# Reordering the block-0 to block-1 hand-over across ScalarE, VectorE and TensorE, and moving the first convolution tap to VectorE for later blocks

A Trainium2 kernel in raw Bass, reviewed for correctness before it was run.

## The reference

~~~python
import jax, jax.numpy as jnp
from jax import lax
import numpy as np
D_MODEL = 1024
BATCH = 1
SEQ = 2048
DEPTH = 1
DEC_BATCH = 1
DEC_SEQ = 64
PAST_LEN = 4096
CHUNK = 64
D_MIX = D_MODEL
ATTN_HEADS = 8
ATTN_KV_HEADS = 2
HEAD_DIM = 64
ATTN_GROUP = ATTN_HEADS // ATTN_KV_HEADS
ATTN_DIM = ATTN_HEADS * HEAD_DIM
KV_DIM = ATTN_KV_HEADS * HEAD_DIM
WINDOW = 128
GLA_HEADS = 4
GLA_DK = 32
GLA_DV = 64
GLA_KDIM = GLA_HEADS * GLA_DK
GLA_VDIM = GLA_HEADS * GLA_DV
GLA_LOWRANK = 16
GLA_TAU = 16.0
CONV_DIM = D_MIX - ATTN_DIM - GLA_VDIM
CONV_WIDTH = 31
NORM_EPS = 1e-6
NEG_INF = -1e30
IN_SPLITS = (ATTN_DIM, KV_DIM, KV_DIM, ATTN_DIM,
             GLA_KDIM, GLA_KDIM, GLA_VDIM, GLA_VDIM, GLA_LOWRANK,
             CONV_DIM, CONV_DIM, CONV_DIM)
IN_COLS = 2832
kernel_name = 'hybrid_streaming_encoder_step'
def rmsnorm(x, g):
    xf = x.astype(jnp.float32)
    xf = xf * lax.rsqrt(jnp.mean(xf * xf, axis=-1, keepdims=True) + NORM_EPS)
    return (xf * g.astype(jnp.float32)).astype(x.dtype)
def layernorm(x, g, b):
    xf = x.astype(jnp.float32)
    mu = jnp.mean(xf, axis=-1, keepdims=True)
    var = jnp.mean(jnp.square(xf - mu), axis=-1, keepdims=True)
    y = (xf - mu) * lax.rsqrt(var + NORM_EPS) * g.astype(jnp.float32) + b.astype(jnp.float32)
    return y.astype(x.dtype)
def alibi_slopes():
    h = jnp.arange(1, ATTN_HEADS + 1, dtype=jnp.float32)
    return jnp.exp2(-8.0 * h / ATTN_HEADS)
def band_attention(q, k_all, v_all, sinks, q_pos0):
    B, L = q.shape[0], q.shape[1]
    C = min(CHUNK, L)
    N = L // C
    band = WINDOW + C
    idx = (jnp.arange(N) * C)[:, None] + jnp.arange(band)[None, :]
    kb = k_all[:, idx].astype(jnp.float32)
    vb = v_all[:, idx].astype(jnp.float32)
    qb = q.astype(jnp.float32).reshape(B, N, C, ATTN_KV_HEADS, ATTN_GROUP, HEAD_DIM)
    q_pos = q_pos0 + jnp.arange(L).reshape(N, C)
    k_pos = q_pos0 - WINDOW + idx
    valid = k_pos >= 0
    s = jnp.einsum('bnqhgd,bnkhd->bnhgqk', qb, kb) * (HEAD_DIM ** -0.5)
    dist = jnp.abs(q_pos[:, :, None] - k_pos[:, None, :]).astype(jnp.float32)
    slopes = alibi_slopes().reshape(ATTN_KV_HEADS, ATTN_GROUP)
    s = s - slopes[None, None, :, :, None, None] * dist[None, :, None, None, :, :]
    s = jnp.where(valid[None, :, None, None, None, :], s, NEG_INF)
    sink = sinks.astype(jnp.float32).reshape(ATTN_KV_HEADS, ATTN_GROUP)[None, None, :, :, None, None]
    m = jnp.maximum(jnp.max(s, axis=-1, keepdims=True), sink)
    p = jnp.exp(s - m)
    w = p / (jnp.sum(p, axis=-1, keepdims=True) + jnp.exp(sink - m))
    o = jnp.einsum('bnhgqk,bnkhd->bnqhgd', w, vb)
    return o.reshape(B, L, ATTN_DIM).astype(q.dtype)
def gla_chunked(q, k, v, log_a, s0):
    B, L, H, _ = q.shape
    DV = v.shape[-1]
    C = min(CHUNK, L)
    N = L // C
    def to_blocks(t):
        return t.astype(jnp.float32).reshape(B, N, C, H, t.shape[-1]).swapaxes(0, 1)
    causal = jnp.tril(jnp.ones((C, C), dtype=bool))
    def step(S, inp):
        qc, kc, vc, gc = inp
        b = jnp.cumsum(gc, axis=1)
        b_last = b[:, -1:]
        q_t = qc * jnp.exp(b)
        k_t = kc * jnp.exp(-b)
        A = jnp.where(causal, jnp.einsum('bthd,bshd->bhts', q_t, k_t), 0.0)
        o = jnp.einsum('bhts,bshv->bthv', A, vc) + jnp.einsum('bthd,bhdv->bthv', q_t, S)
        k_end = kc * jnp.exp(b_last - b)
        S = jnp.exp(b_last[:, 0])[..., None] * S + jnp.einsum('bshd,bshv->bhdv', k_end, vc)
        return S, o
    S, o = lax.scan(step, s0.astype(jnp.float32), (to_blocks(q), to_blocks(k), to_blocks(v), to_blocks(log_a)))
    o = o.swapaxes(0, 1).reshape(B, L, H, DV)
    return o.astype(v.dtype), S
def mixer_layer(x, q_pos0, k_hist, v_hist, gla_s0, conv_hist,
                norm_g, w_in, q_g, k_g, sinks, gla_w_up, gla_b, gla_g,
                conv_w, conv_b, ln_g, ln_b, w_pw, b_pw, w_out):
    B, L, _ = x.shape
    h = rmsnorm(x, norm_g)
    proj = h @ w_in
    offsets = [int(o) for o in np.cumsum(IN_SPLITS)[:-1]]
    aq, ak, av, ag, gq, gk, gv, gg, glr, cv, cgl, cg = jnp.split(proj, offsets, axis=-1)
    q = rmsnorm(aq.reshape(B, L, ATTN_HEADS, HEAD_DIM), q_g)
    k = rmsnorm(ak.reshape(B, L, ATTN_KV_HEADS, HEAD_DIM), k_g)
    v = av.reshape(B, L, ATTN_KV_HEADS, HEAD_DIM)
    k_all = jnp.concatenate([k_hist.astype(k.dtype), k], axis=1)
    v_all = jnp.concatenate([v_hist.astype(v.dtype), v], axis=1)
    y_attn = band_attention(q, k_all, v_all, sinks, q_pos0) * jax.nn.silu(ag)
    new_k = k_all[:, -WINDOW:]
    new_v = v_all[:, -WINDOW:]
    log_a = jax.nn.log_sigmoid((glr @ gla_w_up + gla_b).astype(jnp.float32)) / GLA_TAU
    o, s_fin = gla_chunked(gq.reshape(B, L, GLA_HEADS, GLA_DK) * (GLA_DK ** -0.5),
                           gk.reshape(B, L, GLA_HEADS, GLA_DK),
                           gv.reshape(B, L, GLA_HEADS, GLA_DV),
                           log_a.reshape(B, L, GLA_HEADS, GLA_DK), gla_s0)
    y_gla = rmsnorm(o, gla_g).reshape(B, L, GLA_VDIM) * jax.nn.silu(gg)
    u = cv * jax.nn.sigmoid(cgl)
    u_all = jnp.concatenate([conv_hist.astype(u.dtype), u], axis=1)
    c = lax.conv_general_dilated(u_all, conv_w[:, None, :].astype(u_all.dtype), window_strides=(1,),
                                 padding='VALID', dimension_numbers=('NWC', 'WIO', 'NWC'),
                                 feature_group_count=CONV_DIM) + conv_b
    c = jax.nn.silu(layernorm(c, ln_g, ln_b)) @ w_pw + b_pw
    y_conv = c * jax.nn.silu(cg)
    new_conv = u_all[:, -(CONV_WIDTH - 1):]
    y = jnp.concatenate([y_attn, y_gla.astype(y_attn.dtype), y_conv.astype(y_attn.dtype)], axis=-1) @ w_out
    return x + y.astype(x.dtype), new_k, new_v, s_fin, new_conv
def setup_inputs(seed: int = 0) -> dict:
    key = jax.random.key(seed)
    ks = jax.random.split(key, 24)
    f32 = jnp.float32
    nrm = lambda k, shape, scale: jax.random.normal(k, shape, f32) * scale
    win_rows = min(WINDOW, PAST_LEN)
    return {
        'x_prompt': nrm(ks[0], (BATCH, SEQ, D_MODEL), 1.0),
        'x_sample': nrm(ks[1], (DEC_BATCH, DEC_SEQ, D_MODEL), 1.0),
        'cache_k': nrm(ks[2], (DEPTH, DEC_BATCH, win_rows, ATTN_KV_HEADS, HEAD_DIM), 1.0),
        'cache_v': nrm(ks[3], (DEPTH, DEC_BATCH, win_rows, ATTN_KV_HEADS, HEAD_DIM), 0.5),
        'state_gla': nrm(ks[4], (DEPTH, DEC_BATCH, GLA_HEADS, GLA_DK, GLA_DV), 0.5),
        'state_conv': nrm(ks[5], (DEPTH, DEC_BATCH, CONV_WIDTH - 1, CONV_DIM), 0.5),
        'norm_gain': 1.0 + nrm(ks[6], (DEPTH, D_MODEL), 0.05),
        'w_in': nrm(ks[7], (DEPTH, D_MODEL, IN_COLS), D_MODEL ** -0.5),
        'q_norm_gain': 1.0 + nrm(ks[8], (DEPTH, HEAD_DIM), 0.05),
        'k_norm_gain': 1.0 + nrm(ks[9], (DEPTH, HEAD_DIM), 0.05),
        'attn_sinks': nrm(ks[10], (DEPTH, ATTN_HEADS), 0.5),
        'gla_w_gate_up': nrm(ks[11], (DEPTH, GLA_LOWRANK, GLA_KDIM), GLA_LOWRANK ** -0.5),
        'gla_b_gate': nrm(ks[12], (DEPTH, GLA_KDIM), 0.1),
        'gla_norm_gain': 1.0 + nrm(ks[13], (DEPTH, GLA_DV), 0.05),
        'conv_w': nrm(ks[14], (DEPTH, CONV_WIDTH, CONV_DIM), CONV_WIDTH ** -0.5),
        'conv_b': nrm(ks[15], (DEPTH, CONV_DIM), 0.02),
        'conv_ln_gain': 1.0 + nrm(ks[16], (DEPTH, CONV_DIM), 0.05),
        'conv_ln_bias': nrm(ks[17], (DEPTH, CONV_DIM), 0.02),
        'conv_w_pw': nrm(ks[18], (DEPTH, CONV_DIM, CONV_DIM), CONV_DIM ** -0.5),
        'conv_b_pw': nrm(ks[19], (DEPTH, CONV_DIM), 0.02),
        'w_out': nrm(ks[20], (DEPTH, D_MIX, D_MODEL), D_MIX ** -0.5),
    }
def reference(x_prompt, x_sample, cache_k, cache_v, state_gla, state_conv,
              norm_gain, w_in, q_norm_gain, k_norm_gain, attn_sinks,
              gla_w_gate_up, gla_b_gate, gla_norm_gain,
              conv_w, conv_b, conv_ln_gain, conv_ln_bias, conv_w_pw, conv_b_pw, w_out):
    bp = x_prompt.shape[0]
    zk = jnp.zeros((bp, WINDOW, ATTN_KV_HEADS, HEAD_DIM), x_prompt.dtype)
    zs = jnp.zeros((bp, GLA_HEADS, GLA_DK, GLA_DV), jnp.float32)
    zc = jnp.zeros((bp, CONV_WIDTH - 1, CONV_DIM), x_prompt.dtype)
    yp, ys = x_prompt, x_sample
    pk, pv, ps, pc, sk, sv, ss, sc = [], [], [], [], [], [], [], []
    for l in range(DEPTH):
        params = (norm_gain[l], w_in[l], q_norm_gain[l], k_norm_gain[l], attn_sinks[l],
                  gla_w_gate_up[l], gla_b_gate[l], gla_norm_gain[l],
                  conv_w[l], conv_b[l], conv_ln_gain[l], conv_ln_bias[l], conv_w_pw[l], conv_b_pw[l], w_out[l])
        yp, a, b, c, d = mixer_layer(yp, 0, zk, zk, zs, zc, *params)
        pk.append(a); pv.append(b); ps.append(c); pc.append(d)
        ys, a, b, c, d = mixer_layer(ys, PAST_LEN, cache_k[l], cache_v[l], state_gla[l], state_conv[l], *params)
        sk.append(a); sv.append(b); ss.append(c); sc.append(d)
    return (yp, ys, jnp.stack(pk), jnp.stack(pv), jnp.stack(ps), jnp.stack(pc),
            jnp.stack(sk), jnp.stack(sv), jnp.stack(ss), jnp.stack(sc))
_drawn_inputs = setup_inputs
def setup_inputs(seed=0):
    import zlib
    import numpy as np
    out = dict(_drawn_inputs(seed))
    spreads = {}
    factors = {'q_norm_gain': 23.857,
     'attn_sinks': 57.84,
     'gla_norm_gain': 3.987,
     'conv_b': 8.0,
     'conv_ln_gain': 5.26,
     'conv_ln_bias': 28.061,
     'conv_b_pw': 8.0}
    for name, (base, spread) in spreads.items():
        noise = np.random.default_rng([zlib.crc32(name.encode()), seed]).standard_normal(out[name].shape)
        drawn = base * np.exp(spread * noise) if base else spread * noise
        out[name] = __import__('jax').numpy.asarray(drawn.astype(out[name].dtype))
    for name, factor in factors.items():
        out[name] = (out[name] * factor).astype(out[name].dtype)
    return out
~~~

## The kernel before

This version passed the check below.

Parts that the change does not touch are left out, as marked.

~~~python
from contextlib import ExitStack
import numpy as np
import concourse.bass as bass
from concourse import mybir
ALU = mybir.AluOpType
ACT = mybir.ActivationFunctionType
AX = mybir.AxisListType
F32 = mybir.dt.float32
F32R = mybir.dt.float32r
BF16 = mybir.dt.bfloat16
U16 = mybir.dt.uint16
U32 = mybir.dt.uint32
P = 128
D = 1024
KT = D // P
SEQ = 2048
DEC = 64
CHUNK = 64
TILES = SEQ // P + 1
LAST = TILES - 1
HEADS, KVH, HD = 8, 2, 64
GROUP = HEADS // KVH
GH, GK, GV, LR = 4, 32, 64, 16
CW = 31
HIST = CW - 1
CD = 256
CJ = CD // P
EPS = 1e-6
NEG = -1e30
ATT = HEADS * HD
PAIRS = HEADS // 2
BAND = 3 * CHUNK
AQ, AKV, AG = (0, 512), (512, 256), (768, 512)
GQK, GVC, GGC, GLR = (1280, 256), (1536, 256), (1792, 256), (2048, 16)
CV, CGL, CG = (2064, 256), (2320, 256), (2576, 256)
CHUNKS_A = [[AQ], [AKV], [AG]]
CHUNKS_B = [[CGL, CV], [GLR, GVC], [GGC, CG], [GQK]]
WIDTH_A = [sum(w for _, w in c) for c in CHUNKS_A]
WIDTH_B = [sum(w for _, w in c) for c in CHUNKS_B]
NB = SEQ // 256
WIDE = 256 + DEC
END = NB
CONV = (0, 3, 16, 18, 22, 30, 33, 36, 40, 42, 45, 48)
CONV_END = (0, 4, 24, 28, 34, 48, 52, 56, 62, 62, 62, 62)
U0, U1 = HIST, HIST + 256 + HIST
UB = U1 + DEC
STAGES = 4
STAGE_AT = (0, 512, 1280, 1792)
P_DVE, P_ACT = (0, 1, 2, 4, 6), (3, 5, 7)
INS = ["x_prompt", "x_sample", "cache_k", "cache_v", "state_gla", "state_conv", "norm_gain", "w_in",
       "q_norm_gain", "k_norm_gain", "attn_sinks", "gla_w_gate_up", "gla_b_gate", "gla_norm_gain",
       "conv_w", "conv_b", "conv_ln_gain", "conv_ln_bias", "conv_w_pw", "conv_b_pw", "w_out"]
OUTS = [(1, SEQ, D), (1, DEC, D), (1, 1, P, KVH, HD), (1, 1, P, KVH, HD), (1, 1, GH, GK, GV), (P, CJ, HIST),
        (1, 1, P, KVH, HD), (1, 1, P, KVH, HD), (1, 1, GH, GK, GV), (P, CJ, HIST)]
PARAMS, N_PARAMS = {}, 0
# ... lines 56 to 77 left out
def groups(b):
    if b < 0 or b >= NB:
        return []
    return [(0, 0, 256, (0, 1)), (1, 256, DEC, (2,))] if b == 0 else [(b + 1, 0, 256, (0, 1))]
def groups_before(b):
    return 0 if b <= 0 else b + 1
def tiles(b):
# ... lines 85 to 100 left out
SLOT = slots()
# ... lines 102 to 113 left out
ORDER = banks()
BANK = {s: n % 3 for n, s in enumerate(ORDER)}
# ... lines 116 to 126 left out
W_OUT = KT * sum(WIDTH_B[:3])
W_COLS = W_OUT + 4 * D
def build(nc, ins, consts, x_T, outs):
# ... lines 130 to 132 left out
    xs = nc.dram_tensor("x_normed_scratch", (TILES, P, KT, P), F32, kind="Internal").ap()
    yp, ys, pk_o, pv_o, ps_o, pc_o, sk_o, sv_o, ss_o, sc_o = outs
    es = ExitStack()
    def sb(name, shape, dt=F32, ctx=es):
        return ctx.enter_context(nc.sbuf_tensor(name, shape, dt))
    def sem(name):
        return es.enter_context(nc.semaphore(name))
    with es:
# ... lines 141 to 167 left out
        half = ea.enter_context(nc.sbuf_tensor("half", [P, 832], F32))
# ... lines 169 to 257 left out
        T = [es.enter_context(nc.psum_tensor(f"T{i}", [P, 512], F32)) for i in range(3)]
        J = [es.enter_context(nc.psum_tensor(f"J{i}", [P, 512], F32)) for i in range(3)]
        S = [es.enter_context(nc.psum_tensor(f"S{i}", [P, 512], F32)) for i in range(2)]
# ... lines 261 to 283 left out
        A, B = Pass("a", CHUNKS_A, (0, 1, 2)), Pass("b", CHUNKS_B, (0, 1, 2, 3))
# ... lines 285 to 322 left out
        oT_psum, yg_ready, yg_hi, yg_lo = sem("gla_oT_psum"), sem("gla_y_ready"), sem("gla_y_hi"), sem("gla_y_lo")
        th_ready, u_ready, hist_ready, conv_step = (sem("tanh_ready"), sem("u_ready"), sem("hist_ready"),
                                                   sem("conv_step"))
        gate_raw, gate_mul, gate_done = sem("gate_raw_ready"), sem("gate_multiplied"), sem("gate_ready_b")
        cT_psum, bn_step, ln_mean, ln_r, cn_ready = (sem("cT_psum"), sem("ln_step"), sem("ln_mean"), sem("ln_rinv"),
                                                    sem("conv_normed"))
        cnT_psum, cl_ready, cth_ready, cs_ready = (sem("cnT_psum"), sem("ln_affine_ready"), sem("conv_tanh"),
                                                  sem("conv_silu"))
        pw_psum, yc_ready, yc_hi, yc_lo = sem("pw_psum"), sem("conv_y_ready"), sem("conv_y_hi"), sem("conv_y_lo")
        N_CONSTS_A, N_CONSTS_B = 16 * 5, 2 * 16
# ... lines 333 to 382 left out
                                                   ALU.subtract).then_inc(ps.wlo, 1)
                else:
                    nc.vector.tensor_tensor(lo, src, f(hi), ALU.subtract).then_inc(ps.wlo, 1)
        def x_rows(src_p, src_s, t, cols=slice(0, D)):
            if t.fixed and t.n == LAST:
                return src_s[0, 0:DEC, cols], DEC
            return src_p[0, bass.ds(t.n * P, P), cols], P
        def tokens(t):
            return DEC if t.n == LAST else P
        def taken(t, c):
            return A.taken[c], t.n + (2 if t.n == LAST else 1)
        def chunks_of(t):
            return (0,) if t.n == LAST else (0, 1)
        def own_units(t, units):
            return [u for u in units if u % 2 in chunks_of(t)]
        def y_low_at(at):
            return WIDE + (at + DEC) % WIDE
        def x_slot(ps, t):
            return t.par if ps is A else 1 - t.par
        def load_x_tokens(t):
            need(nc.sync, x_squared, t.n)
            src, rows = x_rows(io["x_prompt"], io["x_sample"], t)
            nc.sync.dma_start(xtok[0:rows, :], src).then_inc(x_token, 16)
            if t.n == LAST:
                nc.sync.dma_start(xtok[DEC:P, :], src).then_inc(x_token, 16)
        def load_x(t):
            need(nc.sync, x_stored[t.par], 16 * t.half)
            src, rows = (xT_s[:, :, :], DEC) if t.n == LAST else (xT_p[t.n], P)
            nc.sync.dma_start(xraw[t.par][:, :, 0:rows], src).then_inc(A.x_loaded[t.par], 16)
        def load_x_half(i):
            ks = half_of_k(i)
# ... lines 414 to 434 left out
        def pair_cols(b, i):
            return slice(i * P, i * P + (DEC if i == 2 else P))
        def split_pair_hi(b, i):
            if b == 0 and i < 2:
                nc.scalar.wait_ge(A.x_loaded[i], 16 * ((TILES + 1 - i) // 2 + 1))
# ... lines 440 to 444 left out
            nc.scalar.activation(xbh[:, :, cols], raw_pair(b)[:, :, cols], ACT.Copy).then_inc(xb_hi, 1)
        def split_pair_lo(b, i):
            nc.vector.wait_ge(xb_hi, tile_no(b, i) + 1)
            cols = pair_cols(b, i)
# ... lines 449 to 871 left out
        def _(act):
            act.wait_ge(first_consts, 16)
            def glu_tanh(b, j):
                n = SLOT["cgl", b, j]
                act.wait_ge(slot_done, n + 1)
                need(act, u_ready, 2 * b + j)
                nc.scalar.activation(th[:, 0:width(b)], bank_of("cgl", b, j)[:, 0:width(b)], ACT.Tanh, scale=0.5).then_inc(
                    th_ready, 1)
            def body_a(t):
# ... lines 881 to 1033 left out
            def take_v(b, i):
# ... lines 1035 to 1041 left out
                nc.scalar.activation(gvt[dst, i, :], bank_of("gv", b, i)[src, LR:LR + 256], ACT.Copy).then_inc(gv_taken, 1)
            def first_tap(b):
                frames = UB - HIST if b == 0 else 256
                act.wait_ge(params_ready, 2 + CJ * b)
                act.wait_ge(u_ready, 2 * b + 2)
                act.wait_ge(hist_ready, b + 1)
                need(act, cT_psum, groups_before(b))
                for j in range(CJ):
                    nc.scalar.activation(acc[:, j, 0:frames], ub[b % 2][:, j, 0:frames], ACT.Identity,
                                         scale=cwh[:, j, 0:1], bias=convp[:, 0, j:j + 1]).then_inc(params_ready, 1)
            def take_gate(b, n):
                at, w = 4 * b + n, width(b)
# ... lines 1054 to 1057 left out
                if n < 2:
                    need(act, yg_ready, groups_before(b))
                else:
                    need(act, yc_ready, groups_before(b - 1))
                nc.scalar.activation(graw[n % 2][:, 0:w], bank_of("gg" if n < 2 else "cg", b, n % 2)[:, 0:w], ACT.Copy)
                nc.scalar.activation(dst, bank_of("gg" if n < 2 else "cg", b, n % 2)[:, 0:w], ACT.Tanh, scale=0.5).then_inc(gate_raw, 1)
# ... lines 1064 to 1098 left out
            def conv_silu(g):
# ... lines 1100 to 1103 left out
                act.wait_ge(cnT_psum, gi + 1)
                need(act, yc_lo, groups_before(max(gi - 1, 0)))
                for j in range(CJ):
                    nc.scalar.activation(cl[:, j, off:off + w], bank[:, j * 256:j * 256 + w], ACT.Identity,
                                         scale=convp[:, 1, j:j + 1], bias=convp[:, 2, j:j + 1]).then_inc(cl_ready, 1)
                act.wait_ge(cl_ready, 2 * gi + 2)
                nc.scalar.activation(cth[:, :, off:off + w], cl[:, :, off:off + w], ACT.Tanh, scale=0.5).then_inc(
                    cth_ready, 1)
            def ln_scale(g):
                gi, _, w, own = g
                rows = slice(0, min(w, P))
                bank = T[2] if own == (2,) else S[0]
                act.wait_ge(ln_r, gi + 1)
# ... lines 1117 to 1121 left out
            def y_hi(g, src, dst, scale, ready, done):
                gi, off, w, own = g
                act.wait_ge(ready, gi + 1)
                b = max(gi - 1, 0)
                if b == 0:
                    act.wait_ge(B.wlo, OUT_HI + STAGES if dst is ybg else len(B.pieces))
# ... lines 1128 to 1131 left out
            OUT_HI = 4 * KT
            def first_block():
                take_v(0, 0)
                split_hi(B, 5 * STAGES, 6 * STAGES)
                take_v(0, 1)
                first_tap(0)
                take_v(0, 2)
                act.wait_ge(A.y_lo, 2 * TILES)
                split_hi(B, 3 * KT, 3 * KT + STAGES)
                take_gate(0, 0)
                take_lowrank(0)
                split_hi(B, 3 * KT + STAGES, 4 * KT)
                take_gate(0, 1)
                log_decay(0)
                decays(0)
                take_gate(0, 2)
                take_kend(0)
                act.wait_ge(zeros_b, 6)
                q_blocks(0)
                take_gate(0, 3)
                take_rest(0)
                take_rest(1)
            def take_rest(h):
                act.wait_ge(A.out_psum, 2 * LAST + h + 1)
                nc.scalar.activation(spare(h), bank_of("outa", LAST, h)[DEC:P, :], ACT.Copy).then_inc(o_low, 1)
            def take_rest_b(h):
                act.wait_ge(slot_done, SLOT["out", 0, 4 + h] + 1)
                need(act, v_same, 2 * TILES + 2 + h if h > 0 else 0)
                bank = bank_of("out", 0, 4 + h)
                nc.scalar.activation(on[0:DEC, 2, :], bank[DEC:P, 0:256], ACT.Copy)
                nc.scalar.activation(gvt[0:DEC, 2, :], bank[DEC:P, 256:512], ACT.Copy).then_inc(o_low, 1)
            def second_block(g, sample):
                o_square(g)
                glu_tanh(1, 0)
                o_square(sample)
                glu_tanh(1, 1)
                act.wait_ge(A.out_psum, 2 * TILES)
                split_hi(B, OUT_HI, OUT_HI + STAGES)
                take_v(1, 0)
                y_hi(g, on_y(g), ybg, 4.0, yg_ready, yg_hi)
                take_v(1, 1)
                y_hi(sample, on_y(sample), ybg, 4.0, yg_ready, yg_hi)
                split_hi(B, OUT_HI + 4, OUT_HI + 6)
                take_gate(1, 0)
                take_lowrank(1)
                take_gate(1, 1)
                log_decay(1)
                ln_scale(g)
                ln_scale(sample)
                first_tap(1)
                take_gate(1, 2)
                conv_silu(g)
                conv_silu(sample)
                split_hi(B, OUT_HI + 6, OUT_HI + 8)
                take_gate(1, 3)
                decays(1)
                for c in (g, sample):
                    y_hi(c, cl[:, :, c[1]:c[1] + c[2]], ybc, 0.25, yc_ready, yc_hi)
                take_kend(1)
                q_blocks(1)
            for b in range(NB + 1):
                cur, done = b < NB, groups(b - 1) if b < NB else []
                if b < 2:
                    first_block() if b == 0 else second_block(done[0], done[1])
                    split_pair_hi(b + 1, 0)
                    split_pair_hi(b + 1, 1)
                    continue
                if not cur:
                    break
                o_square(done[0])
                if b == 2:
                    take_rest_b(0)
                    take_rest_b(1)
                glu_tanh(b, 0)
                glu_tanh(b, 1)
                y_hi(done[0], on_y(done[0]), ybg, 4.0, yg_ready, yg_hi)
                take_v(b, 0)
                first_tap(b)
                take_v(b, 1)
                ln_scale(done[0])
                take_gate(b, 0)
                take_lowrank(b)
                conv_silu(done[0])
                take_gate(b, 1)
                log_decay(b)
                take_gate(b, 2)
                decays(b)
                take_gate(b, 3)
                y_hi(done[0], cl[:, :, 0:256], ybc, 0.25, yc_ready, yc_hi)
                take_kend(b)
                q_blocks(b)
                if b == NB - 1:
                    g = groups(b)[0]
# ... lines 1225 to 1228 left out
                if b + 1 < NB:
                    split_pair_hi(b + 1, 0)
                    split_pair_hi(b + 1, 1)
        @block.vector
        def _(dve):
# ... lines 1234 to 1238 left out
            heads = lambda b: b.rearrange("p (h d) -> p h d", d=HD)
            def glu(b, j):
                n = SLOT["cv", b, j]
                dve.wait_ge(slot_done, n + 1)
# ... lines 1243 to 1246 left out
                nc.vector.scalar_tensor_tensor(ub[b % 2][:, j, U0:U0 + 256], th[:, 0:256], 1.0, bank_of("cv", b, j)[:, 0:256],
                                               ALU.add, ALU.mult).then_inc(u_ready, 1)
            def y_lo_half(t, g):
                dve.wait_ge(A.y_hi, 2 * t.n + g + 1)
# ... lines 1251 to 1284 left out
            def body_a(t):
                t1, t2 = t + 1, t + 2
                def scores_max(n):
                    for c in chunks_of(t):
                        u = 2 * n + c
                        cols = slice((2 - c) * CHUNK if t.n == 0 else 0, BAND)
                        nc.vector.tensor_tensor_reduce(
                            out=unit(u)[:, cols], in0=S[n % 2][:, c * BAND:(c + 1) * BAND][:, cols],
                            in1=bias[:, n, cols], scale=1.0, scalar=sinks[:, n:n + 1],
                            op0=ALU.add, op1=ALU.max, accum_out=mx[:, u:u + 1]).then_inc(s_max, 1)
                def scores_neg(n):
                    nc.vector.tensor_scalar(nmx[:, 2 * n:2 * n + 2], mx[:, 2 * n:2 * n + 2], -1.0, None,
# ... lines 1297 to 1302 left out
                if t.n == LAST:
                    split_pair_lo(0, 2)
                    split_lo(B, STAGES, 2 * STAGES)
                    y_lo_half(t + -1, 0)
# ... lines 1307 to 1355 left out
                if t.real():
                    if t.n == LAST:
                        glu(0, 0)
                    dve.wait_ge(s_psum, 4 * t.n + 3)
                    scores_max(2)
# ... lines 1361 to 1388 left out
                if t.n == LAST:
                    glu(0, 1)
                def pT_lo(g):
                    dve.wait_ge(pt_hi, 4 * t.n + 1 + g * (1 + len(chunks_of(t))))
# ... lines 1393 to 1430 left out
                if t.n == LAST - 1:
                    split_pair_lo(0, 0)
                elif t.real():
                    y_lo_half(t, 0)
                    y_half(t, 1)
                if t.n == LAST:
                    split_lo(B, 4 * STAGES, 5 * STAGES)
            over_tiles(dve, body_a)
            def history(b):
                if b == 0:
                    nc.vector.memset(ub[0][:, :, 0:HIST], 0.0)
                    nc.vector.tensor_scalar(ub[0][:, :, U1 - HIST:U1], uh[:, :, :], 2.0, None, ALU.mult).then_inc(
                        hist_ready, 1)
                else:
                    nc.vector.tensor_copy(ub[b % 2][:, :, 0:HIST], ub[(b - 1) % 2][:, :, 256:U0 + 256]).then_inc(
                        hist_ready, 1)
            def conv(b, a, e):
                frames = UB - HIST if b == 0 else 256
                for n in range(max(a, CJ), e):
                    tap, j = n // CJ, n % CJ
                    src = ub[b % 2][:, j, tap:tap + frames]
                    w = cwh[:, j, tap:tap + 1]
                    if tap == 1:
                        dve.wait_ge(params_ready, 2 + CJ * b + j + 1)
                    else:
                        dve.wait_ge(conv_step, CJ * (CW - 1) * b + n - CJ - 1)
                    nc.vector.scalar_tensor_tensor(acc[:, j, 0:frames], src, w, acc[:, j, 0:frames], ALU.mult,
                                                   ALU.add).then_inc(conv_step, 1)
            def u_out(b):
                i, at = (0, 256) if b == NB - 1 else (1, UB - HIST)
                dve.wait_ge(u_ready, 2 * b + 2)
                nc.vector.tensor_scalar(ust[:, i, :, :], ub[b % 2][:, :, at:at + HIST], 0.5, None, ALU.mult).then_inc(
                    u_copied, 1)
            def o_sums(g):
                gi, _, w, own = g
                rows = slice(0, min(w, P))
                dve.wait_ge(go_sq, gi + 1)
                nc.vector.tensor_reduce(oss[rows, own[0] * GH:own[-1] * GH + GH],
                                        on[rows, own[0]:own[-1] + 1, :].rearrange("p i (h d) -> p (i h) d", d=GV), AX.X,
                                        ALU.add).then_inc(go_ss, 1)
            def o_norm(g):
                gi, _, w, own = g
                rows = slice(0, min(w, P))
                n = len(own) * GH
                bank = T[0] if own == (2,) else S[1]
# ... lines 1476 to 1481 left out
            def y_gla(g):
                gi, off, w, own = g
                b = max(gi - 1, 0)
                dve.wait_ge(oT_psum, gi + 1)
                dve.wait_ge(gate_done, 4 * b + 2)
# ... lines 1487 to 1495 left out
            def ln_stats(g):
                gi, _, w, own = g
                rows = slice(0, min(w, P))
                dve.wait_ge(cT_psum, gi + 1)
                for n, i in enumerate(own):
                    last = nc.vector.bn_stats(bst[rows, i, :], (T[2] if own == (2,) else S[0])[rows, 256 * n:256 * n + 256])
# ... lines 1502 to 1506 left out
            def ln_scale_end(g):
                gi, _, w, own = g
                rows = slice(0, min(w, P))
                bank = T[2] if own == (2,) else S[0]
                dve.wait_ge(ln_r, gi + 1)
# ... lines 1512 to 1521 left out
            def y_conv(g):
                gi, off, w, own = g
                b = max(gi - 1, 0)
                dve.wait_ge(pw_psum, gi + 1)
                dve.wait_ge(gate_done, 4 * b + 4)
# ... lines 1527 to 1531 left out
            def logit_parts(b):
                w = width(b)
                dve.wait_ge(z_psum, b + 1)
                nc.vector.tensor_scalar(zm[:, 0:w], T[1][:, 0:w], 0.0, 0.0625, ALU.min, ALU.mult).then_inc(z_parts, 1)
                dve.wait_ge(z_parts, 2 * b + 1)
                nc.vector.scalar_tensor_tensor(ez[:, 0:w], zm[:, 0:w], 32.0, T[1][:, 0:w], ALU.mult,
# ... lines 1538 to 1617 left out
            OUT_LO = 4 * KT
            def first_block():
                history(0)
                u_out(0)
                conv(0, 0, 3)
                split_lo(B, 3 * KT, 3 * KT + STAGES)
                conv(0, 3, 6)
                split_lo(B, 3 * KT + STAGES, 4 * KT)
                logit_parts(0)
                conv(0, 6, 11)
                decay_sums(0)
                conv(0, 11, 15)
                k_scaled(0)
                conv(0, 15, 18)
                q_scaled(0)
                conv(0, 18, 22)
                q_full(0)
                dve.wait_ge(zeros_b, 6)
                conv(0, 22, 24)
                mask_scores(0, 0)
                mask_scores(0, 1)
                conv(0, 24, 30)
                state(0, 0)
                split_pair_lo(1, 0)
                add_out(A, Tile(0, LAST), 0, bank_of("outa", LAST, 0))
                conv(0, 30, 32)
                state(0, 1)
                mask_scores(0, 2)
                split_pair_lo(1, 1)
                add_out(A, Tile(0, LAST), 1, bank_of("outa", LAST, 1))
            def second_block(g, sample):
                conv(0, 32, 36)
                o_sums(g)
                conv(0, 36, 41)
                o_norm(g)
                history(1)
                glu(1, 0)
                state(0, 2)
                conv(0, 41, 45)
                o_sums(sample)
                conv(0, 45, 49)
                o_norm(sample)
                conv(0, 49, 51)
                glu(1, 1)
                split_lo(B, OUT_LO, OUT_LO + STAGES)
                y_gla(g)
                conv(0, 51, 57)
                y_gla(sample)
                y_lo(g, on_y(g), ybg, 4.0, yg_hi, yg_lo)
                conv(0, 57, 2 * CW)
                split_lo(B, OUT_LO + 4, OUT_LO + 6)
                logit_parts(1)
                ln_stats(g)
                ln_stats(sample)
                y_lo(sample, on_y(sample), ybg, 4.0, yg_hi, yg_lo)
                decay_sums(1)
                conv(1, 0, 6)
                conv_gate(g)
                conv_gate(sample)
# ... lines 1677 to 1682 left out
                y_lo(sample, cl[:, :, 256:WIDE], ybc, 0.25, yc_hi, yc_lo)
                conv(1, 6, 17)
                q_full(1)
                conv(1, 17, 21)
                add(0, 0, 0)
                conv(1, 21, 25)
                add(0, 0, 1)
                mask_scores(1, 0)
                mask_scores(1, 1)
            for b in range(NB + 1):
                p = b - 1
                cur, prev, done = b < NB, b > 0, groups(b - 1) if b < NB else []
                if b < 2:
                    first_block() if b == 0 else second_block(done[0], done[1])
                    if b == 0:
                        continue
                at = CONV_END if b == NB - 1 else CONV
                taps = lambda n: conv(b, at[n], at[n + 1])
                if 1 < b < NB:
                    g = done[0]
                    o_sums(g)
                    conv(p, 48, 52)
                    o_norm(g)
                    history(b)
                    glu(b, 0)
                    conv(p, 52, 2 * CW)
                    ln_stats(g)
                    glu(b, 1)
                    if b == NB - 1:
                        u_out(b)
# ... lines 1713 to 1752 left out
                elif b < NB:
                    split_pair_lo(b + 1, 0)
                    add(p, 1, 0)
                    split_pair_lo(b + 1, 1)
# ... lines 1757 to 1773 left out
        def _(pe):
            def project_b(kind, b, j):
                w = width(b)
                c, at = {"cgl": (0, 0), "cv": (0, 256), "gg": (2, 0), "cg": (2, 256), "gq": (3, 0), "gk": (3, P)}[kind]
# ... lines 1778 to 1798 left out
            def body_a(t):
# ... lines 1800 to 1831 left out
                if t.real():
                    pe.wait_ge(rb_taken, min(t.n + 2, TILES))
                    if t.n == LAST:
                        pe.wait_ge(*taken(t, 2))
# ... lines 1836 to 1841 left out
                if t1.real() and t.n > 1:
                    project(A, t1, 0, bank_of("in", t1.n, 0), 1)
                def scores(n):
                    if n < 2:
                        need(pe, o_sum, 4 * t.n)
# ... lines 1847 to 1941 left out
            def output_b(b, i, h):
                high, low = i * P, y_low_at(i * P)
                bank = empty_bank("out", b, 2 * i + h)
                if h == 0 and (i == 0 or i == 2):
                    pe.wait_ge(yg_lo, groups_before(b + 1) if b > 0 else 1 + i // 2)
                    pe.wait_ge(yc_lo, groups_before(b + 1) if b > 0 else 1 + i // 2)
                for k in range(4):
                    hi, lo = weights(W_OUT + k * D + h * 512, 512)
# ... lines 1950 to 1955 left out
            def output_end(b):
                o_T(groups(b)[0])
                pe.wait_ge(yc_lo, groups_before(b + 1))
                for s in (0, 1):
                    output_half(empty_bank("out", b, s), s // 2, s % 2, (2, 3))
                pe.wait_ge(yg_lo, groups_before(b + 1))
                for s in (0, 1):
                    output_half(bank_of("out", b, s), s // 2, s % 2, (0, 1)).then_inc(slot_done, 1)
# ... lines 1964 to 1975 left out
            def o_T(g):
                gi, off, w, own = g
                bank = T[1 if gi == END else 2]
                pe.wait_ge(go_n, gi + 1)
                need(pe, yg_ready, gi)
                if gi == END:
                    pe.wait_ge(g_state, TILES)
                    pe.wait_ge(cn_ready, gi + 1)
                rows = min(w, P)
                for n, i in enumerate(own):
                    for j in range(CJ):
                        last = nc.tensor.transpose(bank[:, j * 256 + n * P:j * 256 + n * P + rows],
                                                   on[0:rows, i, j * P:(j + 1) * P], ident[0:rows, 0:rows])
                last.then_inc(oT_psum, 1)
            def conv_T(g):
                gi, off, w, own = g
                b = max(gi - 1, 0)
                pe.wait_ge(conv_step, CJ * (CW - 1) * (b + 1))
                bank = T[2] if own == (2,) else S[0]
                if own == (2,):
                    pe.wait_ge(yg_ready, gi + 1)
                if gi == END:
                    pe.wait_ge(a_masked, TILES)
                rows = min(w, P)
                for n, i in enumerate(own):
                    for j in range(CJ):
                        at = U1 - U0 if i == 2 else i * P
                        last = nc.tensor.transpose(bank[0:rows, n * 256 + j * P:n * 256 + (j + 1) * P],
                                                   acc[:, j, at:at + rows], ident[:, :])
                last.then_inc(cT_psum, 1)
            def cn_T(g):
                gi, off, w, own = g
                bank = T[0] if own == (2,) or gi == END else S[1]
                pe.wait_ge(cn_ready, gi + 1)
                if gi == END:
                    pe.wait_ge(ke_taken, NB)
                rows = min(w, P)
                for n, i in enumerate(own):
                    for j in range(CJ):
# ... lines 2015 to 2017 left out
            def pointwise(g):
                gi, off, w, own = g
                pe.wait_ge(cs_ready, gi + 1)
                pe.wait_ge(yg_ready, gi if gi == END else groups_before(max(gi - 1, 0) + 1))
                need(pe, yc_ready, gi)
                pe.wait_ge(cn_ready, groups_before(max(gi - 1, 0) + 1))
                if gi == END:
                    pe.wait_ge(a_masked, TILES)
# ... lines 2026 to 2046 left out
            def kend_T(b):
                pe.wait_ge(kend_ready, b + 1)
                need(pe, cl_ready, 2 * groups_before(b))
                for i in range(2):
                    last = nc.tensor.transpose(T[0][:, i * P:(i + 1) * P], kb[:, i, 3:5, :].rearrange("p c n -> p (c n)"),
# ... lines 2052 to 2054 left out
                last.then_inc(kT_psum, 1)
            def scores(b, i):
                bank = S[0] if i == 1 else T[2]
                by_head = lambda ap: ap.rearrange("p (h n) -> p h n", n=CHUNK)
                pe.wait_ge(qbd_ready, b + 1)
                if i == 0:
                    need(pe, yc_ready, groups_before(b))
                elif i == 1:
                    need(pe, cn_ready, groups_before(b))
                else:
                    pe.wait_ge(a_masked, 1)
# ... lines 2066 to 2072 left out
                last.then_inc(a_psum, 1)
            def state_update(b, own):
                pe.wait_ge(ke_taken, b + 1)
                if own == (2,):
                    pe.wait_ge(g_state, 2)
                for i in own:
                    rows = slice(0, DEC if i == 2 else P)
                    nc.tensor.matmul(T[1][:, 256 * (i % 2):256 * (i % 2) + 256], ke[rows, i, :], gvt[rows, i, :],
                                     start=True, stop=True).then_inc(su_psum, 1)
            def gla_o(b, i):
                n = tile_no(b, i)
                rows = DEC if i == 2 else P
# ... lines 2085 to 2087 left out
                if i == 0:
                    need(pe, cl_ready, 2 * groups_before(b))
                if i < 2:
                    need(pe, g_state, n)
# ... lines 2092 to 2098 left out
            def first_block():
                for i in tiles(0):
                    project_v(0, i)
                project_b("gg", 0, 0)
                lowrank_T(0)
                project_b("gg", 0, 1)
                gate_logits(0)
                project_b("cg", 0, 0)
                project_b("gk", 0, 0)
                project_b("gq", 0, 0)
                kend_T(0)
                project_b("cg", 0, 1)
                scores(0, 0)
                scores(0, 1)
                output(A, Tile(0, LAST), 0, empty_bank("outa", LAST, 0))
                state_update(0, (0, 1))
                gla_o(0, 0)
                output(A, Tile(0, LAST), 1, empty_bank("outa", LAST, 1))
                gla_o(0, 1)
                scores(0, 2)
            def second_block_start(g, sample):
                project_v(1, 0)
                o_T(g)
                project_v(1, 1)
                o_T(sample)
                project_b("gg", 1, 0)
                lowrank_T(1)
                project_b("gg", 1, 1)
                gate_logits(1)
                conv_T(g)
                conv_T(sample)
                project_b("cg", 1, 0)
                cn_T(g)
                cn_T(sample)
                project_b("cg", 1, 1)
            for b in range(NB + 1):
                p = b - 1
                done = groups(b - 1) if b < NB else []
                if b == NB:
                    output_end(p)
                    break
                if b == 0:
                    first_block()
                    continue
                project_b("cgl", b, 0)
                if b == 1:
                    state_update(0, (2,))
                project_b("cv", b, 0)
                if b == 1:
                    gla_o(0, 2)
                project_b("cgl", b, 1)
                project_b("cv", b, 1)
                if b == 1:
                    second_block_start(done[0], done[1])
                else:
                    conv_T(done[0])
                    o_T(done[0])
                    project_v(b, 0)
                    project_v(b, 1)
                    project_b("gg", b, 0)
                    lowrank_T(b)
                    cn_T(done[0])
                    project_b("gg", b, 1)
                    gate_logits(b)
                    project_b("cg", b, 0)
                    pointwise(done[0])
                    project_b("cg", b, 1)
                project_b("gk", b, 0)
                if b == 1:
                    pointwise(done[0])
                project_b("gq", b, 0)
                if b == 1:
                    pointwise(done[1])
                output_b(p, 0, 0)
                kend_T(b)
                output_b(p, 0, 1)
                scores(b, 0)
                scores(b, 1)
                output_b(p, 1, 0)
                if b == NB - 1:
                    conv_T(groups(b)[0])
                state_update(b, (0, 1))
                gla_o(b, 0)
                output_b(p, 1, 1)
                if b == NB - 1:
                    cn_T(groups(b)[0])
                gla_o(b, 1)
                if b == NB - 1:
                    pointwise(groups(b)[0])
# ... lines 2188 to 2204 left out
def packed_params(inputs, reset, mask):
# ... lines 2206 to 2210 left out
    wup[0:LR], wup[LR] = inputs["gla_w_gate_up"][0], inputs["gla_b_gate"][0]
    convp = np.stack([by_channel(inputs[n][0]) for n in ("conv_b", "conv_ln_gain", "conv_ln_bias")], 1)
    out = {"reset": np.ascontiguousarray(reset, np.uint8).view(np.float32), "mask": np.ascontiguousarray(mask, np.uint8).view(np.float32),
           "wpw": np.moveaxis(np.asarray(inputs["conv_w_pw"][0]).reshape(CJ, P, CD), 0, 1),
           "convw": np.moveaxis(by_channel(inputs["conv_w"][0]), 1, 2), "convp": convp,
           "uh": np.moveaxis(by_channel(inputs["state_conv"][0, 0]), 1, 2),
           "glagain": np.tile(inputs["gla_norm_gain"][0], P // GV),
           "bpw": by_channel(inputs["conv_b_pw"][0]), "wup": wup, "sts": sts}
    return np.concatenate([np.asarray(out[n]).reshape(P, w) for n, (_, w, _) in PARAMS.items()], 1)
def kernel(**inputs):
# ... lines 2221 to 2224 left out
    for name in INS:
        a = np.ascontiguousarray(inputs[name])
        arrays[f"in_{name}"] = a
        ins.append(nc.dram_tensor(f"in_{name}", a.shape, mybir.dt.from_np(a.dtype), kind="ExternalInput").ap())
    bias, ident, reset, mask = shape_constants()
    for n, a in enumerate((bias, ident, packed_params(inputs, reset, mask))):
        a = np.ascontiguousarray(a)
        arrays[f"const_{n}"] = a
        consts.append(nc.dram_tensor(f"const_{n}", a.shape, mybir.dt.from_np(a.dtype), kind="ExternalInput").ap())
    x_T = []
    for n, (a, tok) in enumerate(((inputs["x_prompt"], P), (inputs["x_sample"], DEC))):
# ... lines 2236 to 2238 left out
        x_T.append(nc.dram_tensor(f"xT_{n}", a.shape, mybir.dt.from_np(a.dtype), kind="ExternalInput").ap())
    outs = [nc.dram_tensor(f"out_{n}", shape, F32, kind="ExternalOutput").ap() for n, shape in enumerate(OUTS)]
# ... lines 2241 to 2247 left out
~~~

## The change

The change shortens the hand-over between the first two blocks. ScalarE splits block 1's x before the leftover output rows, VectorE makes its first low half earlier, and TensorE starts the first block-1 projection before the last GLA work of block 0. From block 2 on, the first convolution tap runs on VectorE as a `tensor_scalar`, which frees ScalarE. `conv_steps` restates the running total of `conv_step` for blocks with 60 steps and blocks with 62.

~~~diff
--- before.py
+++ after.py
@@ -394,8 +394,10 @@
         def chunks_of(t):
             return (0,) if t.n == LAST else (0, 1)
         def own_units(t, units):
             return [u for u in units if u % 2 in chunks_of(t)]
+        def conv_steps(b):
+            return CJ * (CW * b - min(b, 2))
         def y_low_at(at):
             return WIDE + (at + DEC) % WIDE
         def x_slot(ps, t):
             return t.par if ps is A else 1 - t.par
@@ -1148,8 +1150,10 @@
                 take_kend(0)
                 act.wait_ge(zeros_b, 6)
                 q_blocks(0)
                 take_gate(0, 3)
+                split_pair_hi(1, 0)
+                split_pair_hi(1, 1)
                 take_rest(0)
                 take_rest(1)
             def take_rest(h):
                 act.wait_ge(A.out_psum, 2 * LAST + h + 1)
@@ -1162,10 +1166,10 @@
                 nc.scalar.activation(gvt[0:DEC, 2, :], bank[DEC:P, 256:512], ACT.Copy).then_inc(o_low, 1)
             def second_block(g, sample):
                 o_square(g)
                 glu_tanh(1, 0)
+                glu_tanh(1, 1)
                 o_square(sample)
-                glu_tanh(1, 1)
                 act.wait_ge(A.out_psum, 2 * TILES)
                 split_hi(B, OUT_HI, OUT_HI + STAGES)
                 take_v(1, 0)
                 y_hi(g, on_y(g), ybg, 4.0, yg_ready, yg_hi)
@@ -1192,10 +1196,11 @@
             for b in range(NB + 1):
                 cur, done = b < NB, groups(b - 1) if b < NB else []
                 if b < 2:
                     first_block() if b == 0 else second_block(done[0], done[1])
-                    split_pair_hi(b + 1, 0)
-                    split_pair_hi(b + 1, 1)
+                    if b == 1:
+                        split_pair_hi(2, 0)
+                        split_pair_hi(2, 1)
                     continue
                 if not cur:
                     break
                 o_square(done[0])
@@ -1205,9 +1210,8 @@
                 glu_tanh(b, 0)
                 glu_tanh(b, 1)
                 y_hi(done[0], on_y(done[0]), ybg, 4.0, yg_ready, yg_hi)
                 take_v(b, 0)
-                first_tap(b)
                 take_v(b, 1)
                 ln_scale(done[0])
                 take_gate(b, 0)
                 take_lowrank(b)
@@ -1445,16 +1449,26 @@
                     nc.vector.tensor_copy(ub[b % 2][:, :, 0:HIST], ub[(b - 1) % 2][:, :, 256:U0 + 256]).then_inc(
                         hist_ready, 1)
             def conv(b, a, e):
                 frames = UB - HIST if b == 0 else 256
-                for n in range(max(a, CJ), e):
+                base = conv_steps(b)
+                by_act = CJ if b < 2 else 0
+                for n in range(max(a, by_act), e):
                     tap, j = n // CJ, n % CJ
                     src = ub[b % 2][:, j, tap:tap + frames]
                     w = cwh[:, j, tap:tap + 1]
-                    if tap == 1:
+                    if tap == 0:
+                        if j == 0:
+                            dve.wait_ge(u_ready, 2 * b + 2)
+                            dve.wait_ge(hist_ready, b + 1)
+                            dve.wait_ge(cT_psum, groups_before(b))
+                        nc.vector.tensor_scalar(acc[:, j, 0:frames], src, w, convp[:, 0, j:j + 1], ALU.mult,
+                                                ALU.add).then_inc(conv_step, 1)
+                        continue
+                    if tap == 1 and b < 2:
                         dve.wait_ge(params_ready, 2 + CJ * b + j + 1)
                     else:
-                        dve.wait_ge(conv_step, CJ * (CW - 1) * b + n - CJ - 1)
+                        dve.wait_ge(conv_step, base + n - by_act - 1)
                     nc.vector.scalar_tensor_tensor(acc[:, j, 0:frames], src, w, acc[:, j, 0:frames], ALU.mult,
                                                    ALU.add).then_inc(conv_step, 1)
             def u_out(b):
                 i, at = (0, 256) if b == NB - 1 else (1, UB - HIST)
@@ -1635,11 +1649,12 @@
                 dve.wait_ge(zeros_b, 6)
                 conv(0, 22, 24)
                 mask_scores(0, 0)
                 mask_scores(0, 1)
-                conv(0, 24, 30)
+                conv(0, 24, 27)
+                split_pair_lo(1, 0)
                 state(0, 0)
-                split_pair_lo(1, 0)
+                conv(0, 27, 30)
                 add_out(A, Tile(0, LAST), 0, bank_of("outa", LAST, 0))
                 conv(0, 30, 32)
                 state(0, 1)
                 mask_scores(0, 2)
@@ -1651,15 +1666,16 @@
                 conv(0, 36, 41)
                 o_norm(g)
                 history(1)
                 glu(1, 0)
+                conv(0, 41, 45)
                 state(0, 2)
-                conv(0, 41, 45)
+                conv(0, 45, 48)
                 o_sums(sample)
-                conv(0, 45, 49)
+                conv(0, 48, 50)
+                glu(1, 1)
+                conv(0, 50, 53)
                 o_norm(sample)
-                conv(0, 49, 51)
-                glu(1, 1)
                 split_lo(B, OUT_LO, OUT_LO + STAGES)
                 y_gla(g)
                 conv(0, 51, 57)
                 y_gla(sample)
@@ -1989,9 +2005,9 @@
                 last.then_inc(oT_psum, 1)
             def conv_T(g):
                 gi, off, w, own = g
                 b = max(gi - 1, 0)
-                pe.wait_ge(conv_step, CJ * (CW - 1) * (b + 1))
+                pe.wait_ge(conv_step, conv_steps(b + 1))
                 bank = T[2] if own == (2,) else S[0]
                 if own == (2,):
                     pe.wait_ge(yg_ready, gi + 1)
                 if gi == END:
@@ -2113,10 +2129,8 @@
                 output(A, Tile(0, LAST), 0, empty_bank("outa", LAST, 0))
                 state_update(0, (0, 1))
                 gla_o(0, 0)
                 output(A, Tile(0, LAST), 1, empty_bank("outa", LAST, 1))
-                gla_o(0, 1)
-                scores(0, 2)
             def second_block_start(g, sample):
                 project_v(1, 0)
                 o_T(g)
                 project_v(1, 1)
@@ -2141,13 +2155,16 @@
                     first_block()
                     continue
                 project_b("cgl", b, 0)
                 if b == 1:
-                    state_update(0, (2,))
+                    gla_o(0, 1)
+                    scores(0, 2)
                 project_b("cv", b, 0)
                 if b == 1:
+                    state_update(0, (2,))
+                project_b("cgl", b, 1)
+                if b == 1:
                     gla_o(0, 2)
-                project_b("cgl", b, 1)
                 project_b("cv", b, 1)
                 if b == 1:
                     second_block_start(done[0], done[1])
                 else:
~~~

## The check

The check is the build for the chip, then a run in the instruction-level simulator with its race detector on. The run must end, and the outputs must be finite and agree with the reference within bounds. The ways it can end:

A. it passes
B. a data race: two accesses to the same memory (SBUF, PSUM or DRAM) that nothing orders, a PSUM bank conflict among them
C. a semaphore race: a wait that different increments can meet, or an increment or clear that is not ordered with a wait and can change what the wait sees
D. deadlock or hang: instructions wait on each other for ever, whether the build finds the cycle, the simulator stops, or the run times out
E. NaN or inf turns up in an output or on the way
F. wrong values: finite, but they differ from the reference by more than the check allows
G. a read of memory that was never written or still holds another tile's data, or an access out of bounds
H. the build refuses the kernel: no space, an operand or instruction that the hardware rules do not allow, or a check of the builder such as low-precision accumulation
I. the chip stops the program with an error

## The review, before the run

**PE order against VectorE order, block 0 to 1 (highest risk).** TensorE now ends `first_block` at `output(A, Tile(0, LAST), 1, ...)`. It then runs `project_b("cgl", 1, 0)`, and only afterwards `gla_o(0, 1)` and `scores(0, 2)`.

VectorE's `first_block` still ends `state(0, 1)`, `mask_scores(0, 2)`, `split_pair_lo(1, 1)`, `add_out(..., 1, ...)`. Only `split_pair_lo(1, 0)` was moved up.

- `mask_scores(0, 2)` consumes the third tile's scores. Its producer is `scores(0, 2)`, through `last.then_inc(a_psum, 1)`.
- `scores(0, 2)` now follows `project_b("cgl", 1, 0)` in TensorE's program.
- That projection has width 256, so it spans columns 0:128 and 128:256 of block 1's split x. The second half's low part comes only from `split_pair_lo(1, 1)`.
- `split_pair_lo(1, 1)` follows `mask_scores(0, 2)` in VectorE's program.

The cycle is VectorE `mask_scores(0, 2)`, PE `scores(0, 2)`, PE `project_b("cgl", 1, 0)`, VectorE `split_pair_lo(1, 1)`. With `a_psum` at 2, VectorE wants 3. The split count stops at four (three in block 0, plus `(1, 0)`), while the projection needs five. The old PE order issued `scores(0, 2)` first, so the cycle is new. The body of `project_b` is not shown. The one escape is that `cgl` skips the low part of x, which is unlikely beside the hi/lo splitting used elsewhere.

**Convolution step coverage, `second_block`.** The calls are now `conv(0, 48, 50)`, `conv(0, 50, 53)`, then the untouched `conv(0, 51, 57)`. Steps 51 and 52 run twice.

- Tap 25 for j=1 and tap 26 for j=0 are added twice, so the values are wrong.
- `conv_step` ends block 0 at 62 instead of 60. `conv_T` waits for `conv_steps(1)` = 2·(31−1) = 60, which is reached after step 59, so PE may read `acc` while steps 60 and 61 write it.
- Step 53 waits for 50, already met by the first run of 51, so nothing makes it wait for the second run of 51 on `acc[:, 1]`. The Trainium skill's VectorE page says program order on that engine does not protect a read after a write.

This would be a data race, then wrong numbers. It lies in `second_block`, which VectorE cannot reach while stuck in `mask_scores(0, 2)`.

**Closed suspicions.**
- `conv_steps`: 0, 60, 120, 182, ... matches 60 steps for b<2 and 62 after. For b≥2, step n waits `base + n - 1`, which is exactly steps 0..n−2.
- The tap-0 `tensor_scalar` waits `u_ready`, `hist_ready` and `cT_psum >= groups_before(b)` at j=0, covering both j. `cwh` and `convp` were ready from earlier blocks.
- Dropping `first_tap(b)` for b≥2 removes `params_ready` increments; its tap-1 wait is gated by `b < 2`.
- Splits for later blocks: (1, ·) moved into `first_block`, (2, ·) kept under `if b == 1`. None is lost or doubled.
- `split_pair_hi(1, ·)` ahead of `take_rest`: it follows `take_gate(0, 3)`, which needs `cg` 0,1, the last block-0 projection, so PE has finished with the old x.
- `glu_tanh(1, 1)` before `o_square(sample)`: it needs `u_ready` 3, from `glu(1, 0)`, which VectorE issues before `o_sums(sample)`. No cycle there.
- `state(0, 2)` needs `state_update(0, (2,))`, now after `cv` 1,0. That is compatible with VectorE's order.
- Shapes and dtypes of the new `tensor_scalar` match `first_tap`. There is no new allocation.

**Least trust:** `project_b("cgl", 1, 0)` placed ahead of `scores(0, 2)` while `split_pair_lo(1, 1)` stays behind `mask_scores(0, 2)`. The repeated convolution steps come next.

Chances: A 1%, B 15%, C 2%, D 76%, E 1%, F 3%, G 1%, H 1%, I 0%.

Forecast: D

## The result

The version deadlocked.

~~~text
DeadlockException: Deadlock detected!
simulate(): machine quiescent with 48 timeline(s) still parked — deadlock:
  core 0 I-10342: parked on DeviceAcquire { device: Engine { engine: PE, component: WAIT_STAGE }, role: OTHER, parts: DeviceParts { mask: 65535, mode: 0 } }
  core 0 I-10342: parked on SemWait { wait: SyncWait { sync_type: semaphore, id: 152, ant_name: Some("x_pair_lo"), wait_mode: sem_ge_imm, wait_value: Some(5), wait_reg: None }, receive_overhead_ns: 29 }
  core 0 I-10343: parked on DeviceAcquire { device: Engine { engine: PE, component: WAIT_STAGE }, role: OTHER, parts: DeviceParts { mask: 65535, mode: 0 } }
  core 0 I-10344: parked on DeviceAcquire { device: Engine { engine: PE, component: WAIT_STAGE }, role: OTHER, parts: DeviceParts { mask: 65535, mode: 0 } }
  core 0 I-10345: parked on DeviceAcquire { device: Engine { engine: PE, component: WAIT_STAGE }, role: OTHER, parts: DeviceParts { mask: 65535, mode: 0 } }
  core 0 I-10346: parked on DeviceAcquire { device: Engine { engine: PE, component: WAIT_STAGE }, role: OTHER, parts: DeviceParts { mask: 65535, mode: 0 } }
  core 0 I-10347: parked on DeviceAcquire { device: Engine { engine: PE, component: WAIT_STAGE }, role: OTHER, parts: DeviceParts { mask: 65535, mode: 0 } }
  core 0 I-10348: parked on DeviceAcquire { device: Engine { engine: PE, component: WAIT_STAGE }, role: OTHER, parts: DeviceParts { mask: 65535, mode: 0 } }
  core 0 I-10349: parked on DeviceAcquire { device: Engine { engine: PE, component: WAIT_STAGE }, role: OTHER, parts: DeviceParts { mask: 65535, mode: 0 } }
  core 0 I-1035
~~~

## The repair

A later version passed the same check. Against the failing version:

~~~diff
--- before.py
+++ after.py
@@ -1646,44 +1646,44 @@
                 q_scaled(0)
                 conv(0, 18, 22)
                 q_full(0)
                 dve.wait_ge(zeros_b, 6)
                 conv(0, 22, 24)
                 mask_scores(0, 0)
                 mask_scores(0, 1)
                 conv(0, 24, 27)
                 split_pair_lo(1, 0)
+                split_pair_lo(1, 1)
                 state(0, 0)
                 conv(0, 27, 30)
                 add_out(A, Tile(0, LAST), 0, bank_of("outa", LAST, 0))
                 conv(0, 30, 32)
                 state(0, 1)
                 mask_scores(0, 2)
-                split_pair_lo(1, 1)
                 add_out(A, Tile(0, LAST), 1, bank_of("outa", LAST, 1))
             def second_block(g, sample):
                 conv(0, 32, 36)
                 o_sums(g)
                 conv(0, 36, 41)
                 o_norm(g)
                 history(1)
                 glu(1, 0)
                 conv(0, 41, 45)
                 state(0, 2)
                 conv(0, 45, 48)
                 o_sums(sample)
                 conv(0, 48, 50)
                 glu(1, 1)
                 conv(0, 50, 53)
                 o_norm(sample)
                 split_lo(B, OUT_LO, OUT_LO + STAGES)
                 y_gla(g)
-                conv(0, 51, 57)
+                conv(0, 53, 57)
                 y_gla(sample)
                 y_lo(g, on_y(g), ybg, 4.0, yg_hi, yg_lo)
                 conv(0, 57, 2 * CW)
                 split_lo(B, OUT_LO + 4, OUT_LO + 6)
                 logit_parts(1)
                 ln_stats(g)
                 ln_stats(sample)
                 y_lo(sample, on_y(sample), ybg, 4.0, yg_hi, yg_lo)
                 decay_sums(1)
~~~

## Which parts matter

Each of these was run through the same check:

- only the part of the repair at lines 1655 to 1655 (from `state(0, 0)`) of the failing version: failed with a data race ("RaceCondition: Single-core race (core 0) / READ(xb1raw) without proper synchronization with prior op WRITE(wraw) that updates weights_loaded_b0 to 240, but this READ only waited on weights_loaded_b0 >= 224. The prior op is SDMA packets on HWDGE queue of SP (qSPDynamicHW) engines 0,1,2,3,4,5,6,7,8,9,10,11,12,13,14,15 (#212 on engine 0). / Prior Instruction I-424 :  SP DMACopy wait:S[weights_lo_b]>=29 out=[dt.float32@wraw_set:[[2304, 128], [1, 512]]] in=[dt.float32@in_w_out_set+524288:[[1024, 128], [1, 512]]] queue=qSPDynamicHW mode=Copy oob_is_err=True cc")
- only the part of the repair at lines 1661 to 1661 (from `split_pair_lo(1, 1)`) of the failing version: deadlocked, as before
- only the part of the repair at lines 1680 to 1680 (from `conv(0, 51, 57)`) of the failing version: deadlocked, as before
- the repair without its part at lines 1655 to 1655 (from `state(0, 0)`) of the failing version: deadlocked, as before
- the repair without its part at lines 1661 to 1661 (from `split_pair_lo(1, 1)`) of the failing version: failed with a data race ("RaceCondition: Single-core race (core 0) / READ(xb1raw) without proper synchronization with prior op WRITE(wraw) that updates weights_loaded_b0 to 240, but this READ only waited on weights_loaded_b0 >= 224. The prior op is SDMA packets on HWDGE queue of SP (qSPDynamicHW) engines 0,1,2,3,4,5,6,7,8,9,10,11,12,13,14,15 (#212 on engine 0). / Prior Instruction I-424 :  SP DMACopy wait:S[weights_lo_b]>=29 out=[dt.float32@wraw_set:[[2304, 128], [1, 512]]] in=[dt.float32@in_w_out_set+524288:[[1024, 128], [1, 512]]] queue=qSPDynamicHW mode=Copy oob_is_err=True cc")
- the repair without its part at lines 1680 to 1680 (from `conv(0, 51, 57)`) of the failing version: failed with a data race ("RaceCondition: Single-core race (core 0) / READ(acc) without proper synchronization with prior op WRITE(acc) which is DVE instruction #1102, but this READ is only synchronized with DVE instructions through #1101. / Prior Instruction I-5048 : DVE TensorScalarPtr wait:S[conv_step]>=48 out=[dt.float32@acc_set+350:[[700, 128], [1, 350]]] in=[dt.float32@ub0_set+405:[[760, 128], [1, 350]], dt.float32@cwh_set+56:[[62, 128], [1, 1]], dt.float32@acc_set+350:[[700, 128], [1, 350]]] op0=AluOpType.mult reverse0=False op1=AluOpType.add reverse1=False apply_transpose=")

## Why

The first failure is a wait cycle between TensorE and VectorE at the hand-over from block 0 to block 1.

TensorE order after the change: `output(A, Tile(0, LAST), 1, ...)`, then `project_b("cgl", b, 0)` with b = 1, then `gla_o(0, 1)` and `scores(0, 2)`. Before the change the last two stood at the end of `first_block`, ahead of the projection.

VectorE order in the failing version: `split_pair_lo(1, 0)`, `state(0, 0)`, `add_out(..., 0, ...)`, `state(0, 1)`, `mask_scores(0, 2)`, `split_pair_lo(1, 1)`.

The tool parks PE on `x_pair_lo` with `wait_value: Some(5)`. Block 0 gives three low splits and `split_pair_lo(1, 0)` gives the fourth. The fifth is `split_pair_lo(1, 1)`, which follows `mask_scores(0, 2)`. That call needs the scores TensorE issues in `scores(0, 2)`, which is behind the parked projection. TensorE waits for VectorE's later split, and VectorE waits for TensorE's later scores.

**What the runs of parts show.**
- Inserting `split_pair_lo(1, 1)` before `state(0, 0)` is the part that removes the deadlock. Alone, it moves the failure on to a race. The repair without it still deadlocks.
- Deleting the old `split_pair_lo(1, 1)` alone still deadlocks, since the fifth increment then never comes. With the insertion it is needed. If both calls stay, the run fails on READ(xb1raw) against the weight load into `wraw`. That run differs from the passing version only by the repeated call. The likely reading is that the second call reads raw x after its bytes were given to weights, but the tool text does not name the reader.
- Changing `conv(0, 51, 57)` to `conv(0, 53, 57)` has no part in the deadlock. It removes a second fault that the deadlock hid.

**The second fault.** `conv(0, 50, 53)` runs steps 50 to 52, and `conv(0, 51, 57)` starts again at 51. The tool's prior write is step 51: `cwh_set+56` is 31 + 25 (j = 1, tap 25), n = 2·25 + 1 = 51, and its wait is 51 − 2 − 1 = 48, as printed. Step 53 waits for 50, a count the first run of 51 already gave, so it does not wait for the second run on the same half of `acc`. The repeated steps would also add two products twice and lift block 0's total from 60 to 62, while `conv_T` waits for 60. The run stopped at the race, so wrong values were not seen.

**Cure or silence.** The repair cures both faults. Each block-1 low split runs once, ahead of the VectorE work that depends on late TensorE work. Each convolution step runs once. No wait is weakened.

**Not settled.** VectorE's own parked line is cut off. The bodies of `state`, `mask_scores` and `project_b` are left out. VectorE might therefore stop already at `state(0, 1)`, if that waits for the moved `gla_o(0, 1)`; the cycle would have the same shape. The tool also does not say which of the two runs of step 51 is the prior write, nor which instruction is the reader of `acc`.

## On a chip

The deadlock would hang a chip too: the engines run separate instruction streams joined only by semaphores, and the Trainium skill's page on debugging hangs names an unsatisfiable set of semaphore waits as a cause. With the deadlock removed, the repeated convolution steps would also do harm, since the code adds two products twice; that rests on the code alone.

## The review in hindsight

The forecast and the cause were right. The deciding step was to write out both engines' orders and count the semaphore: "The split count stops at four (three in block 0, plus `(1, 0)`), while the projection needs five." The tool's `wait_value: Some(5)` on `x_pair_lo` is that count. The review marked that the body of `project_b` was not shown and named the one escape, which the run closed.

It also found the repeated steps 51 and 52, and placed them rightly behind the deadlock. The run of the repair without that part then reported a race on `acc`, with step 51 as the prior write.

One small overstatement: VectorE is said to be "stuck in `mask_scores(0, 2)`". The printed tool text does not show VectorE's place, and `state(0, 1)` stands before it with its body left out, while `gla_o(0, 1)` was moved as well.

## What to carry to other kernels

When work moves past other work on one engine, list the program order of every engine that exchanges semaphores with it. Check that each producer which the work now in front waits for does not stand behind a consumer of the work that now follows it. When one call is moved, look at its sibling calls too: here `split_pair_lo(1, 0)` moved up and `split_pair_lo(1, 1)` did not. When ranges are recut, check that they join end to end, because a deadlock can hide a repeated step until it is removed. When moving a call, delete the old one: with both calls left in, the run failed with a race between a read of `xb1raw` and a weight load into `wraw`.
